# A change to a kernel

A Trainium2 kernel in raw Bass. Each change is traced through the code before it is run; then its result is given, and at the end why.

## The inputs

From the reference program:

~~~python
D_MODEL = 1024
BATCH = 1
SEQ = 512
DEPTH = 1
HEAD_DIM = 64
BRANCH_WIDTH = 8 * HEAD_DIM
RWKV_HEADS = BRANCH_WIDTH // HEAD_DIM
RWKV_WIDTH = BRANCH_WIDTH
RWKV_W_LORA = 64
RWKV_A_LORA = 64
RWKV_G_LORA = 128
RWKV_LN_EPS = 64e-5
NSA_HEADS = BRANCH_WIDTH // HEAD_DIM
NSA_KV_GROUPS = 2
NSA_WIDTH = BRANCH_WIDTH
NSA_KV_WIDTH = NSA_KV_GROUPS * HEAD_DIM
CMP_STRIDE = 16
CMP_LEN = 2 * CMP_STRIDE
CMP_HIDDEN = 256
SEL_BLOCK = 64
SEL_TOPK = 16
SEL_OVERLAP_W = (1.0, 2.0, 2.0, 2.0, 1.0)
SEL_FORCE_SCORE = 1e4
NSA_WINDOW = 512
Q_BLOCK = 128
SWA_HEADS = BRANCH_WIDTH // HEAD_DIM
SWA_KV_HEADS = 2
SWA_WIDTH = BRANCH_WIDTH
SWA_KV_WIDTH = SWA_KV_HEADS * HEAD_DIM
SWA_WINDOW = 128
REL_BUCKETS = 32
REL_MAX_DIST = 1024
FFN_HIDDEN = ((8 * D_MODEL + 3 * 256 - 1) // (3 * 256)) * 256
N_BRANCHES = 3
NORM_EPS = 1e-6
NEG_INF = -1e30
RWKV_COLS = 3 * RWKV_WIDTH + RWKV_W_LORA + RWKV_A_LORA + RWKV_G_LORA
NSA_COLS = NSA_WIDTH + 6 * NSA_KV_WIDTH + 3 * NSA_HEADS
~~~

## The kernel

This version passes the check below. Parts that the changes do not touch are left out, as marked.

~~~python
import numpy as np
import concourse.bass as bass
from concourse import mybir
F32 = mybir.dt.float32
F32R = mybir.dt.float32r
ALU = mybir.AluOpType
ACT = mybir.ActivationFunctionType
AX = mybir.AxisListType
T, D, P = 512, 1024, 128
HD, NH = 64, 8
BW = NH * HD
KC = D // P
# ... lines 13 to 17 left out
NCMP = T // 16 - 1
WIN = 128
C = 64
CH = 256
# ... lines 22 to 98 left out
NPAIR = NF // 2
# ... lines 100 to 103 left out
NRAW, NSPL = 4, 2
# ... lines 105 to 112 left out
RAW1 = NRAW + 2
def down_slot(r):
    q = r % RAW1 if r < 2 * NPAIR else (r - 2 * NPAIR) % NRAW
    return (DN0 + q) % NRAW if q < NRAW else q
def down_loaded(r):
    s = down_slot(r)
    before = sum(LOADS[m] for m in range(s, DN0, NRAW)) if s < NRAW else 0
# ... lines 120 to 127 stand in the diff
    return sum(not is_cmp(m) for m in range(n))
DENSE = [n for n in range(NJ) if not is_cmp(n)]
CMPS = [n for n in range(NJ) if is_cmp(n)]
def slot_of(n):
    return NSPL + 6 if is_cmp(n) else HOME.get(n, group_of(n) % NSPL)
# ... lines 133 to 182 left out
def build(nc, x, w_in, w_branch, w_out, w_gate, w_up, w_down, w2, a2, g2, ck1, ck2, cv1, cv2, sinks, rel_bias,
# ... lines 184 to 196 left out
    MISC = per.take("MISC", [P, 96])
    RINV_AT = per.at
# ... lines 199 to 209 left out
    def at(name, kb, shape, dt=F32):
        return Region(Z + int(kb * KB)).take(name, shape, dt)
# ... lines 212 to 246 left out
    NQ = at("NQ", 110.5, [P, 10, T])
# ... lines 248 to 287 left out
    XTOK = at("XTOK", 24, [P, 4, D])
    XWHI = at("XWHI", 40, [P, 4, 8, P], F32R)
    XWLO = at("XWLO", 56, [P, 4, 8, P], F32R)
    GPM = at("GPM", 16, [P, D])
    OX = at("OX", 88, [P, 2, D])
    X1TOK = at("X1TOK", 96, [P, 4, D])
# ... lines 294 to 297 left out
    SB = at("SB", 88, [P, NPAIR, 3, H2])
    A2HI = at("A2HI", 0, [P, NPAIR, 4, H2], F32R)
    A2LO = at("A2LO", 44, [P, NPAIR, 4, H2], F32R)
    FTG = at("FTG", 121, [P, 2, T])
    GPF = at("GPF", 121, [P, D])
    WX = at("WXHI", 125, [P, 2, T], F32R), at("WXLO", 129, [P, 2, T], F32R)
# ... lines 304 to 311 stand in the diff
    UC = Region(RINV_AT).take("UC", [P, 4, T])
    HOT = at("HOT", 24, [33, 1024])
    TBL = at("TBL", 28, [33, 16])
    VR = at("VR", 29, [8, 1024])
    SNK = MISC[:, 0:8]
# ... lines 317 to 321 left out
    FSS, FSTD, FBIAS, FRINV, FEPS = (MISC[:, a:b] for a, b in ((46, 54), (54, 58), (58, 62), (62, 66), (66, 70)))
    OSS, OSTD, OBIAS, ORINV, XSS, XRINV = (MISC[:, a:b] for a, b in (
# ... lines 324 to 333 left out
    x1_rows = nc.dram_tensor("x1_rows", (T, D), F32, kind="Internal").ap()
# ... lines 335 to 338 left out
    psum = [nc.alloc_psum_tensor(f"ps{n}", [P, T], F32) for n in range(8)]
    DB, R = psum[0:2], psum[2:8]
    DB4 = [DB[0], DB[1], R[0], R[1]]
    def head_cols(n, jj, sink=0):
        w = keys_of(n) + sink
        return slice(w * jj, w * jj + w)
    def out_bank(t, dh):
        return psum[(2, 3, 4, 5, 0, 1, 6, 7)[4 * dh + t]]
    P1, P5, P7, P6 = psum[4:6], psum[6:8], psum[0:2], psum[2:4]
    def down_raw(r):
        s = down_slot(r)
# ... lines 350 to 364 left out
    sem = lambda name: nc.alloc_semaphore(name)
    con_in, x_in, par_in, wsmall_in, hot_in = sem("con_in"), [sem(f"x_in{t}") for t in range(4)], sem("par_in"), sem("wsmall_in"), sem("hot_in")
    tb_in, tbs_in, g2_in, cw2_in, rows_out = sem("tb_in"), sem("tbs_in"), sem("g2_in"), sem("cw2_in"), sem("rows_out")
    w_loaded = [sem(f"w_loaded{s}") for s in range(NRAW)]
    spill_out = [sem(f"spill_out{e}") for e in range(NSTAGE)]
    swq_in, gates_in = sem("swq_in"), [sem(f"gates_in{s}") for s in range(2)]
    w_hi, w_lo, dense_done, dense_evac = sem("w_hi"), sem("w_lo"), sem("dense_done"), sem("dense_evac")
    prow_T, prow_ok, rel_mm, rel_ok, rel_tbl = sem("prow_T"), sem("prow_ok"), sem("rel_mm"), sem("rel_ok"), sem("rel_tbl")
    rel_in = sem("rel_in")
    xT_done, xsq_ok, xlo_ok, xsum_ok = sem("xT_done"), sem("xsq_ok"), sem("xlo_ok"), sem("xsum_ok")
    xhigh_ok = sem("xhigh_ok")
    norm_ss, norm_std, norm_rinv = sem("norm_ss"), sem("norm_std"), sem("norm_rinv")
    mixed_ok, tanh_ok, eps_ok = sem("mixed_ok"), sem("tanh_ok"), sem("eps_ok")
    zmm_done, sig_ok = sem("zmm_done"), sem("sig_ok")
    kk_raw, kk_sq, kk_ss, kk_rinv, kk_bc, kk_ok = (sem(s) for s in (
        "kk_raw", "kk_sq", "kk_ss", "kk_rinv", "kk_bc", "kk_ok"))
    selt_in, selt_ok = sem("selt_in"), sem("selt_ok")
    cum_ok = sem("cum_ok")
    exp_ok, arbk_ok, ag_mm, bkend_ok, vt_T, vt_ok, bkt_T, bkt_ok = (sem(s) for s in (
        "exp_ok", "arbk_ok", "ag_mm", "bkend_ok", "vt_T", "vt_ok", "bkt_T", "bkt_ok"))
    am_ok, g_ok, inv_mm, inv_dve, inv_act = (sem(s) for s in ("am_ok", "g_ok", "inv_mm", "inv_dve", "inv_act"))
    tv_mm, t1_mm, t1_ok, sa_mm, sa_dve, sa_act, s_mm, ys_mm, y_ok, st_ok = (sem(s) for s in (
        "tv_mm", "t1_mm", "t1_ok", "sa_mm", "sa_dve", "sa_act", "s_mm", "ys_mm", "y_ok", "st_ok"))
    gn_mean, gn_c, gn_sq, gn_var, gn_bp, gn_bmm, gn_b, gn_rinv, gn_bc, gn_n, gn_aff, gn_ok = (sem(s) for s in (
        "gn_mean", "gn_c", "gn_sq", "gn_var", "gn_bp", "gn_bmm", "gn_b", "gn_rinv", "gn_bc", "gn_n", "gn_aff", "gn_ok"))
    vtok_T, vtok_ok, gl_ok, gl_T, glt_ok = (sem(s) for s in ("vtok_T", "vtok_ok", "gl_ok", "gl_T", "glt_ok"))
    xf_ok, xhi_ok, xsplit_ok, cmp_read, hg_u, hg_t, hg_ok, kv_mm, kv_ok = (sem(s) for s in (
        "xf_ok", "xhi_ok", "xsplit_ok", "cmp_read", "hg_u", "hg_t", "hg_ok", "kv_mm", "kv_ok"))
    qk_mm, sc_ok, p_exp, rd_ok, p_ok, snk_ok, p_T, pt_dve, pt_act, pv_mm, o_ev = (sem(s) for s in (
        "qk_mm", "sc_ok", "p_exp", "rd_ok", "p_ok", "snk_ok", "p_T", "pt_dve", "pt_act", "pv_mm", "o_ev"))
    zero_ok, hi_piece = sem("zero_ok"), sem("hi_piece")
    split_hi, split_lo = sem("split_hi"), sem("split_lo")
    ohi_ok, olo_ok, gsig_ok, mt_ok, mhi_ok, mlo_ok = (sem(s) for s in (
        "ohi_ok", "olo_ok", "gsig_ok", "mt_ok", "mhi_ok", "mlo_ok"))
    xtok_in, gpm_in, out_t, o_sq, o_bias, o_std, ox_ok = (sem(s) for s in (
        "xtok_in", "gpm_in", "out_t", "o_sq", "o_bias", "o_std", "ox_ok"))
    x1_ok, x1T, x1_sq, h2hi_ok, h2lo_ok, diag_ok = (sem(s) for s in (
        "x1_ok", "x1T", "x1_sq", "h2hi_ok", "h2lo_ok", "diag_ok"))
# ... lines 403 to 410 stand in the diff
        return w_loaded[down_slot(r)] if down_slot(r) < NRAW else raw_in
    def chunked(w, c0, n=P):
        return w.rearrange("(k p) n -> p k n", p=P)[:, :, c0:c0 + n]
    def job_sources(n):
        kind, i, part, _ = JOBS[n]
        every, full = slice(0, P), slice(0, {"cmp": CH, "out": T}.get(kind, P))
        if kind in ("nsa", "swa") and i < 4:
            c = (NSA0 if kind == "nsa" else SWA0) + HD * i
            return [(every, slice(0, HD), chunked(w_in, c, HD)), (every, slice(HD, P), chunked(w_in, c + 4 * HD, HD))]
# ... lines 420 to 425 left out
        if kind == "gate":
            return [(every, full, chunked(w_in, GATE0 + (i % 3) * D + P * (i // 3)))]
# ... lines 428 to 431 left out
        if kind == "branch":
            heads = w_branch[i % 3].rearrange("(g j d) n -> g d j n", g=2, d=HD)
            return [(slice(HD * g, HD * g + HD), full, heads[g][:, :, P * (i // 3):P * (i // 3) + P]) for g in range(2)]
# ... lines 435 to 449 left out
    class Chain:
        def __init__(self, eng, name):
            self.eng, self.sem, self.n = eng, nc.alloc_semaphore(name), 0
        def do(self, ins):
            self.n += 1
            ins.then_inc(self.sem, 1)
        def link(self, ins):
            self.do(ins)
            self.eng.wait_ge(self.sem, self.n)
        def settle(self):
            self.eng.wait_ge(self.sem, self.n)
    selt = con[0:64, CON["selT"]:CON["selT"] + 4 * P].rearrange("h (m p) -> h m p", m=4)
    block = nc.Block()
    with block:
        @block.sync
        def _(sp):
# ... lines 466 to 469 left out
            for n in range(FF0):
                if n == 1:
                    x_tile(3)
                if n == 2:
                    sp.dma_start(HOT[:, :], hot).then_inc(hot_in, 16)
                    sp.dma_start(SNK, bass.AP(sinks.tensor, 0, [[0, P], [1, NH]])).then_inc(hot_in, 16)
                    sp.dma_start(MASK[:, :], con[:, NCONP:NCON]).then_inc(hot_in, 16)
                if n == 3:
                    sp.dma_start(SELT[0][:, :, :], selt).then_inc(selt_in, 16)
                    sp.dma_start(WA[0:64, :], w2).then_inc(wsmall_in, 16)
                    sp.dma_start(WA[64:128, :], a2).then_inc(wsmall_in, 16)
                if n - 4 in SPILLED:
                    sp.wait_ge(dense_evac, group_of(n - 4) + 1)
                    sp.dma_start(spilled[SPILLED.index(n - 4)], stage(n - 4)).then_inc(spill_sem(n - 4), 16)
                if n == ATT_JOB + 3:
                    sp.wait_ge(gn_ok, 4)
                    spilled_before(sp, SW0 + 6)
                    sp.dma_start(SWQ[:, :, :], spilled[0:6].rearrange("b p t -> p b t")).then_inc(swq_in, 16)
                for d in range(GS, KC):
                    if n == MERGE0 + max(1, 3 * (d - 2)):
                        sp.wait_ge(qk_mm, NST)
                        if d >= 5:
                            sp.wait_ge(mt_ok, d - 4)
                        spilled_before(sp, GC0)
                        at0, e0 = 3 * d % 15, 6 + 3 * (d - GS)
                        sp.dma_start(GATES[:, at0:at0 + 3, :], spilled[e0:e0 + 3].rearrange("b p t -> p b t"))\
                            .then_inc(gates_in[(d - GS) % 2], 16)
                if n >= NRAW:
                    sp.wait_ge(w_lo, n - NRAW + 1)
                for part, cols, src in job_sources(n):
                    sp.dma_start(raw_of(n)[part, :, cols], src).then_inc(w_loaded[n % NRAW], 16)
            sp.wait_ge(dense_done, OUT0)
            sp.dma_start(XTOK[:, :, :], x.rearrange("(t p) d -> p t d", p=P)).then_inc(xtok_in, 16)
            sp.dma_start(GPM[:, :], bass.AP(par1.tensor, par1.offset + P * PAR["g_post_mix"], [[0, P], [1, D]])).then_inc(gpm_in, 16)
            wg, wu = (w.rearrange("(k p) n -> p k n", p=P) for w in (w_gate, w_up))
            with sp.Fori(0, NF // 2) as i:
                for u in range(4):
                    n = FF0 + u
                    sp.wait_ge(w_lo, i * 4 + (n - NRAW + 1))
                    sp.dma_start(WRAW[:, n % NRAW, :, :],
                                 (wg, wu)[u % 2][:, :, bass.ds(i * (2 * P) + P * (u // 2), P)])\
                        .then_inc(w_loaded[n % NRAW], 16)
            for r in range(2 * NPAIR):
                s, f = down_slot(r), r // 2 * 2
                if r < NRAW:
                    sp.wait_ge(w_lo, DN0 - NRAW + r + 1)
                elif r < RAW1:
# ... lines 517 to 522 stand in the diff
                else:
                    sp.dma_start(down_raw(r)[:, 0, :], w_down[(f + 1) * P:(f + 2) * P, T:D]).then_inc(raw_sem(r), 16)
                if r == RAW1:
                    sp.dma_start(GPF[:, :], bass.AP(par1.tensor, par1.offset + P * PAR["g_post_ffn"], [[0, P], [1, D]]))\
                        .then_inc(gpm_in, 16)
# ... lines 528 to 534 stand in the diff
                    .then_inc(raw_sem(r), 16)
            sp.wait_ge(dense_done, DN0 + 2 * NPAIR + 4)
            sp.wait_ge(x1_moved, 16)
# ... lines 538 to 544 stand in the diff
            sp.wait_ge(out_stored, 128)
        @block.gpsimd
        def _(pool):
            pool.memset(TBL[:, :], NEG).then_inc(rel_tbl, 1)
            pool.wait_ge(rel_tbl, 1)
            pool.dma_start(TBL[0:32, :], rel_bias).then_inc(rel_in, 16)
            def lo_part(n, chunks):
                hi, lo = split_of(n)
                return pool.tensor_tensor(lo[:, 0:chunks, :], WRAW[:, n % NRAW, 0:chunks, :],
                                          hi[:, 0:chunks, :].bitcast(F32), ALU.subtract)
            def hi_part(n, k0, k1):
                return pool.tensor_copy(WHI[:, slot_of(n), k0:k1, :], WRAW[:, n % NRAW, k0:k1, :])
            def whole_tile(n):
                if n in POOL_HI:
                    pool.wait_ge(w_loaded[n % NRAW], loaded_value(n))
                    pool.wait_ge(dense_done, slot_free(n))
                    hi_part(n, 0, width_of(n)).then_inc(w_hi, 1)
                pool.wait_ge(w_hi, n + 1)
# ... lines 563 to 566 left out
            def split_upto(count):
                while split["at"] < min(count, int(_ends[TAIL0 - NS0 - 1])):
# ... lines 569 to 578 left out
                    else:
                        hi.then_inc(w_hi, 1)
                        pool.wait_ge(w_hi, n + 1)
                    lo = pool.tensor_tensor(WLO[:, slot_of(n), k:k + 2, :], WRAW[:, n % NRAW, k:k + 2, :],
                                            WHI[:, slot_of(n), k:k + 2, :].bitcast(F32), ALU.subtract)
# ... lines 584 to 624 left out
            for u in range(4):
                if u == 2:
                    pool.wait_ge(xtok_in, 16)
                    for n in range(8):
                        t, cols = n // 2, slice(T * (n % 2), T * (n % 2) + T)
                        pool.wait_ge(ox_ok, n + 1)
                        pool.tensor_tensor(X1TOK[:, t, cols], OX[:, t % 2, cols], XTOK[:, t, cols], ALU.add).then_inc(x1_ok, 1)
                pool.wait_ge(w_hi, FF0 + u + 1)
                lo_part(FF0 + u, 8).then_inc(w_lo, 1)
            with pool.Fori(0, NF // 2 - 1) as i:
# ... lines 635 to 647 stand in the diff
            act.dma_start(PRAW[0:NPAR1, 0, :], par1).then_inc(par_in, 16)
            act.dma_start(PRAW[0:NPAR2, 1, :], par2).then_inc(par_in, 16)
            act.wait_ge(eps_ok, 1)
            act.activation(MISC[:, 70:72], EPSC, ACT.Sqrt)
            def hi_part(n):
# ... lines 653 to 655 left out
                if n in (2, TAIL0):
                    act.wait_ge(w_hi, n)
                act.activation(split_of(n)[0][:, 0:width_of(n), :], WRAW[:, n % NRAW, 0:width_of(n), :],
                               ACT.Copy).then_inc(w_hi, 1)
# ... lines 660 to 673 left out
            act.activation(XRINV, XSS, ACT.Sqrt, scale=1.0 / D, bias=EPSC[:, 0:1]).then_inc(norm_std, 1)
            def x_high(kv):
                act.wait_ge(xf_ok, 4 * kv + 4)
                act.activation(XHI[kv][:, :, :], XF[kv][:, :, :], ACT.Copy).then_inc(xhi_ok, 1)
            for n in range(2, NS0):
# ... lines 679 to 684 left out
                if n == AT["rwkv", 5, 0]:
                    act.wait_ge(selt_in, 16)
                    act.activation(SELR[0][:, :, :], SELT[0][:, :, :], ACT.Copy).then_inc(selt_ok, 1)
                    act.wait_ge(hot_in, 48)
                    act.activation(SELW[:, :], mask("sel"), ACT.Copy).then_inc(selt_ok, 1)
                    act.activation(BONR[:, :], bones, ACT.Copy).then_inc(selt_ok, 1)
# ... lines 691 to 785 left out
            for m in range(4):
                act.wait_ge(gn_n, m + 1)
                act.activation(TMP[:, m, :], TMP[:, m, :], ACT.Identity, scale=par("ln_w", m),
                               bias=par("ln_b", m)).then_inc(gn_aff, 1)
# ... lines 790 to 809 left out
            def exps(n):
# ... lines 811 to 819 left out
                for g in range(2):
                    act.wait_ge(sc_ok, 2 * n + g + 1)
                    for jj in range(len(j)):
                        u, cols = len(j) * g + jj, head_cols(n, jj, kind == "swa")
                        last = act.activation(EB[:, n % 3, g, cols], EB[:, n % 3, g, cols], ACT.Exp, scale=-1.0,
                                              bias=st[:, 0, u:u + 1], accum_out=st[:, 1, u:u + 1])
# ... lines 826 to 882 left out
            def out_stats(t):
# ... lines 884 to 891 left out
                act.activation(OSTD[:, t:t + 1], OSS[:, 4 + t:5 + t], ACT.Sqrt, scale=1.0 / D,
                               bias=OBIAS[:, t:t + 1]).then_inc(o_std, 1)
# ... lines 894 to 913 left out
            act.activation(XRINV, XSS, ACT.Sqrt, scale=1.0 / D, bias=EPSC[:, 0:1]).then_inc(norm_std, 1)
            hi_part(FF0 + 2)
            hi_part(FF0 + 3)
            act.dma_start(x1_rows.rearrange("(t p) d -> p t d", p=P), X1TOK[:, :, :]).then_inc(x1_moved, 16)
# ... lines 918 to 920 left out
            def hidden_high(i):
                act.wait_ge(sa_ok, 4 * i + 3)
                act.activation(SAHI[:, i, :, :], SA[:, i, :, :], ACT.Copy).then_inc(s_hi, 1)
            def pair_high(r):
                act.wait_ge(t_ok, r // 2 * 3 + r % 2 + 2)
                if r >= 4:
                    act.wait_ge(dense_done, DN0 + r - 3)
                elif r:
                    act.wait_ge(dense_done, DN0 - (r == 1))
                act.activation(down_split(r)[0], down_raw(r), ACT.Copy).then_inc(w_hi, 1)
            def keep_t2(i):
                if i == 0:
                    act.wait_ge(dense_done, DN0)
                act.activation(T2S[:, i, :], down_raw(2 * i + 1)[:, 0, :], ACT.Copy).then_inc(kept_ok, 1)
            def second_high(i):
                act.wait_ge(dense_done, DN0 + 2 * i + 2)
                act.wait_ge(sa_ok, 4 * i + 4)
                act.activation(A2HI[:, i, 0:3, :], SB[:, i, :, :], ACT.Copy).then_inc(s_hi, 1)
            for i in range(NPAIR):
# ... lines 940 to 944 left out
                    hi_part(FF0 + 4 * i + 3)
                if last:
                    pair_high(0)
                else:
                    hi_part(FF0 + 4 * i + 4)
# ... lines 950 to 965 stand in the diff
                if i < 4:
                    act.wait_ge(dense_done, DN0 + r - 3)
                else:
                    act.wait_ge(dense_done, DN0 + 2 * NPAIR + i - 3)
# ... lines 970 to 1019 stand in the diff
            link, do = chain.link, chain.do
            state = {"evac": 0}
            def evac_rinv(n, dst):
                dve.wait_ge(dense_done, n + 1)
                return dve.tensor_tensor(dst, DB[group_of(n) % 2][:, :], RINV[:, :], ALU.mult)
            def evac(n):
# ... lines 1026 to 1029 left out
                if kind in ("nsa", "swa") and i < 4:
                    dst = NQ[:, i, :] if kind == "nsa" else stage(n)
                    dve.wait_ge(dense_done, n + 1)
                    ins = dve.scalar_tensor_tensor(out=dst, in0=DB[group_of(n) % 2][:, :], scalar=HD ** -0.5,
# ... lines 1034 to 1041 left out
            def gelu():
                dve.wait_ge(cmp_read, 1)
                link(dve.tensor_tensor(HT[:, :, :], HG[:, :, :], HG[:, :, :], ALU.mult))
                link(dve.tensor_scalar(HT[:, :, :], HT[:, :, :], 0.044715, 1.0, ALU.mult, ALU.add))
                dve.tensor_tensor(HT[:, :, :], HT[:, :, :], HG[:, :, :], ALU.mult).then_inc(hg_u, 1)
            def gelu_end():
                dve.wait_ge(hg_t, 1)
                link(dve.scalar_tensor_tensor(out=HG[:, :, :], in0=HT[:, :, :], scalar=1.0, in1=HG[:, :, :],
                                              op0=ALU.add, op1=ALU.mult))
                dve.tensor_scalar(HG[:, :, :], HG[:, :, :], 0.5, None, ALU.mult).then_inc(hg_ok, 1)
            def compress_in(kv, quarter):
# ... lines 1053 to 1055 left out
                p = slice(64 * g, 64 * g + 64)
                src = NQ[p, 4 + kv, :]
                v = bass.AP(src.tensor, src.offset + l, [list(src.ap[0]), [2, 16], [16, NCMP]])
                dve.tensor_tensor(XF[kv][64 * l:64 * l + 64, :, g * NCMP:(g + 1) * NCMP], v,
                                  pe[p, :, l:l + 1].broadcast_to([64, 16, NCMP]), ALU.add).then_inc(xf_ok, 1)
            def compress_low(kv):
                dve.wait_ge(xhi_ok, kv + 1)
                dve.tensor_tensor(XLO[kv][:, :, :], XF[kv][:, :, :], XHI[kv][:, :, :].bitcast(F32), ALU.subtract)\
# ... lines 1064 to 1440 left out
            for d in range(KC):
                gates = GATES[:, 3 * d % 15:3 * d % 15 + 3, :]
                for b in range(3):
                    dve.wait_ge(gsig_ok, 3 * d + b + 1)
                    dve.wait_ge(dense_done, n + 1)
                    if b == 0:
                        if d >= 2:
                            dve.wait_ge(mhi_ok, d - 1)
                        ins = dve.tensor_tensor(MT[:, d % 2, :], DB[group_of(n) % 2][:, :], gates[:, 0, :], ALU.mult)
                    else:
                        ins = dve.tensor_tensor(DSH2[:, b - 1, :], DB[group_of(n) % 2][:, :], gates[:, b, :], ALU.mult)
                    ins.then_inc(dense_evac, 1)
                    dve.wait_ge(dense_evac, group_of(n) + 1)
                    if b:
                        ins = dve.tensor_tensor(MT[:, d % 2, :], MT[:, d % 2, :], DSH2[:, b - 1, :], ALU.add)
                        if b == 1:
                            link(ins)
# ... lines 1458 to 1464 left out
            dve.wait_ge(o_sq, 4)
            dve.tensor_scalar(OBIAS, OSS[:, 0:4], 1.0 / D, EPS, ALU.mult, ALU.add).then_inc(o_bias, 1)
            dve.wait_ge(gpm_in, 16)
            def x_out(t):
                dve.wait_ge(o_std, t + 1)
                link(dve.reciprocal(ORINV[:, t:t + 1], OSTD[:, t:t + 1]))
                for dh in range(2):
                    if t >= 2:
                        dve.wait_ge(x1_ok, 2 * (t - 2) + dh + 1)
                    cols = slice(T * dh, T * dh + T)
                    dve.scalar_tensor_tensor(out=OX[:, t % 2, cols], in0=out_bank(t, dh)[:, :], scalar=ORINV[:, t:t + 1],
                                             in1=GPM[:, cols], op0=ALU.mult, op1=ALU.mult).then_inc(ox_ok, 1)
            def h2_low(h):
                for k in range(KC):
                    dve.wait_ge(h2hi_ok, 8 * h + 2 * (k // 2) + 2)
                    cols = slice(256 * h, 256 * h + 256)
                    dve.scalar_tensor_tensor(out=HLO[:, k, cols], in0=x1_block(h, k), scalar=par("g_pre_ffn", k),
                                             in1=HHI[:, k, cols].bitcast(F32), op0=ALU.mult, op1=ALU.subtract).then_inc(h2lo_ok, 1)
# ... lines 1483 to 1489 left out
            link(dve.reciprocal(XRINV, XRINV))
# ... lines 1491 to 1494 left out
            dve.wait_ge(norm_rinv, 1)
            dve.wait_ge(x1_sq, 4)
            dve.tensor_scalar(FEPS, XSS, EPS / D, EPS * EPS, ALU.mult, ALU.add)
            def halves(ap):
                return ap.rearrange("p (h n) -> p h n", h=2)
# ... lines 1500 to 1509 stand in the diff
                    dve.wait_ge(x1_moved, 16)
                dst = SA[:, i, 0:4:3, :] if f == 0 else SB[:, i, 0:3:2, :]
                dve.tensor_tensor(dst, halves(SQ[:, f, :]), halves(DB4[2 * f + 1][:, :]), ALU.mult).then_inc(ff_hid, 1)
            def hidden_sums(i):
                dve.wait_ge(ff_hid, 2 * i + 2)
                dve.tensor_tensor(SA[:, i, 1, :], SA[:, i, 3, :], SB[:, i, 2, :], ALU.add).then_inc(sa_ok, 1)
                dve.wait_ge(sa_ok, 4 * i + 1)
                dve.tensor_tensor(SA[:, i, 2, :], SA[:, i, 1, :], SA[:, i, 0, :], ALU.subtract).then_inc(sa_ok, 1)
                dve.tensor_tensor(SA[:, i, 3, :], SA[:, i, 0, :], SA[:, i, 3, :], ALU.subtract).then_inc(sa_ok, 1)
                dve.wait_ge(sa_ok, 4 * i + 3)
                dve.tensor_tensor(SB[:, i, 1, :], SB[:, i, 0, :], SA[:, i, 2, :], ALU.subtract).then_inc(sa_ok, 1)
            def hidden_low(i):
                dve.wait_ge(s_hi, i + 1)
                dve.wait_ge(sa_ok, 4 * i + 4)
                dve.tensor_tensor(SALO[:, i, :, :], SA[:, i, :, :], SAHI[:, i, :, :].bitcast(F32), ALU.subtract).then_inc(s_lo, 1)
            def weight_sums(i):
                x, y = down_raw(2 * i), down_raw(2 * i + 1)
                for r in (2 * i, 2 * i + 1):
                    dve.wait_ge(raw_sem(r), down_loaded(r))
                dve.tensor_tensor(y[:, 1, :], y[:, 0, :], x[:, 1, :], ALU.subtract).then_inc(t_ok, 1)
                dve.wait_ge(t_ok, 3 * i + 1)
                dve.tensor_tensor(x[:, 1, :], x[:, 1, :], x[:, 0, :], ALU.subtract).then_inc(t_ok, 1)
                dve.wait_ge(t_ok, 3 * i + 2)
                dve.tensor_tensor(y[:, 0, :], y[:, 0, :], x[:, 1, :], ALU.subtract).then_inc(t_ok, 1)
# ... lines 1534 to 1541 stand in the diff
                dve.tensor_tensor(A2LO[:, i, 0:3, :], SB[:, i, :, :], A2HI[:, i, 0:3, :].bitcast(F32), ALU.subtract)\
                   .then_inc(s_lo, 1)
            for i in range(NPAIR):
# ... lines 1545 to 1567 stand in the diff
                dve.wait_ge(kept_ok, i + 1)
                dve.tensor_tensor(T2S[:, i, :], down_raw(r)[:, 0, :], T2S[:, i, :], ALU.subtract).then_inc(t_ok, 1)
            def direct_low(i):
                hi, lo = down_split(2 * NPAIR + i)
                dve.wait_ge(w_hi, DN0 + 2 * (NPAIR + i) + 1)
                dve.wait_ge(t_ok, 3 * NPAIR + i + 1)
# ... lines 1574 to 1580 stand in the diff
                direct_low(i)
                sum_low(i)
            dve.wait_ge(p_full, 2)
            for a in range(2):
                dve.wait_ge(kept_ok, NPAIR + a + 1)
                dve.tensor_tensor(UC[:, a, :], P6[a][:, :], UC[:, a, :], ALU.add).then_inc(uc_ok, 1)
            dve.wait_ge(p_full, 3)
            for a in range(2):
                dve.wait_ge(uc_ok, a + 1)
                dve.tensor_tensor(UC[:, 2 + a, :], P7[a][:, :], UC[:, a, :], ALU.add).then_inc(uc_ok, 1)
            dve.wait_ge(dense_done, DN0 + 2 * NPAIR)
            for a in range(2):
                dve.wait_ge(uc_ok, 3 + a)
                dve.tensor_tensor(UC[:, 2 + a, :], P5[a][:, :], UC[:, 2 + a, :], ALU.add).then_inc(uc_ok, 1)
            for i in range(2, NPAIR):
# ... lines 1596 to 1630 stand in the diff
            def rhs(n, k):
                kind, i, part, _ = JOBS[n]
                if kind == "cmp":
                    kv, c = i, 4 * part + k
                    return XHI[kv][:, c, :], XLO[kv][:, c, :]
# ... lines 1636 to 1643 left out
            def cmp_product(n, k, hi, lo, start, stop):
                kv = JOBS[n][1]
                dst, cols = R[4][0:2 * NCMP, CH * kv:CH * kv + CH], slice(2 * k, 2 * k + 2)
                whi, wlo = (w[:, cols, :].rearrange("p k n -> p (k n)") for w in split_of(n))
                pe.matmul(dst, hi, whi, start=start, stop=False)
                pe.matmul(dst, lo, whi, start=False, stop=False)
                return pe.matmul(dst, hi, wlo, start=False, stop=stop)
# ... lines 1651 to 1657 left out
            def steps(count):
                for _ in range(count):
# ... lines 1660 to 1662 left out
                    if k == 0:
                        pe.wait_ge(*((w_lo, n + 1) if kind == "cmp" else (w_hi, n + 1)))
# ... lines 1665 to 1673 left out
                    else:
                        order = products_of(n)
                        first_low = min(a for a, (which, _) in enumerate(order) if which == "low")
                        whi, wlo = split_of(n)
# ... lines 1678 to 1761 left out
            for cp in range(4):
# ... lines 1763 to 1793 left out
                for c in range(2):
                    for m in range(4):
                        j, cols = 4 * c + m, slice((4 * c + m) * C, (4 * c + m + 1) * C)
# ... lines 1797 to 1849 left out
                for c in range(2):
                    g = 2 * cp + c
                    pe.wait_ge(st_ok, g + 1)
                    for m in range(4):
                        cols = slice(m * C, (m + 1) * C)
# ... lines 1855 to 2037 left out
            def out_product(dst, j, kk, t, start, stop):
                k, cols = 2 * (j % 4) + kk, slice(t * P, (t + 1) * P)
                whi, wlo = (w.rearrange("p k n -> p (k n)")[:, T * kk:T * kk + T] for w in split_of(OUT0 + j))
# ... lines 2041 to 2049 left out
            for kk in range(2):
                whi = split_of(OUT0)[0].rearrange("p k n -> p (k n)")[:, T * kk:T * kk + T]
                for t in range(4):
                    cols = slice(t * P, (t + 1) * P)
# ... lines 2054 to 2056 left out
            for kk in range(2):
                wlo = split_of(OUT0)[1].rearrange("p k n -> p (k n)")[:, T * kk:T * kk + T]
# ... lines 2059 to 2083 left out
            def first_half_tile(u, h, chunks=range(KC)):
                hi, lo = split_of(FF0 + u)
                cols = slice(256 * h, 256 * h + 256)
# ... lines 2087 to 2102 left out
            pe.wait_ge(x1_ok, 6)
# ... lines 2104 to 2106 left out
            pe.wait_ge(x1_ok, 8)
# ... lines 2108 to 2120 left out
            def half_product(dst, ahi, alo, whi, wlo, tiles, start, stop):
                for t in tiles:
                    cols = slice(t * P, (t + 1) * P)
                    pe.matmul(dst[t][:, :], ahi[:, cols], whi, start=start, stop=False, skip_group_check=True)
                    pe.matmul(dst[t][:, :], alo[:, cols], whi, start=False, stop=False, skip_group_check=True)
                    last = pe.matmul(dst[t][:, :], ahi[:, cols], wlo, start=False, stop=stop, skip_group_check=True)
                return last
            def first_pass(i, dst, operand, r, half):
                (whi, wlo), start, stop = down_split(r), i == 0, i == NPAIR - 1
                return half_product(dst, SAHI[:, i, operand, :], SALO[:, i, operand, :], whi[:, half, :], wlo[:, half, :],
                                    range(2), start, stop)
            for i in range(NPAIR):
                pe.wait_ge(s_lo, i + 1)
                pe.wait_ge(x_lo, 2 * i + 1)
                last = first_pass(i, P1, 0, 2 * i, 0)
                if i == NPAIR - 1:
                    last.then_inc(p_full, 1)
                    pe.wait_ge(x_lo, 2 * i + 2)
                    first_pass(i, P6, 2, 2 * i + 1, 0).then_inc(p_full, 1)
                    first_pass(i, P7, 3, 2 * i + 1, 1).then_inc(p_full, 1)
                    first_pass(i, P5, 1, 2 * i, 1).then_inc(dense_done, 2)
                    continue
                first_pass(i, P5, 1, 2 * i, 1).then_inc(dense_done, 1)
                if i == 0:
                    pe.wait_ge(ff_hid, NF - 1)
                pe.wait_ge(x_lo, 2 * i + 2)
                first_pass(i, P7, 3, 2 * i + 1, 1)
                if i == 0:
                    pe.wait_ge(ff_hid, NF)
# ... lines 2150 to 2161 stand in the diff
                if i == 0:
                    pe.wait_ge(kept_ok, NPAIR + 2)
                second_pass(i, P1, 0)
                if i == 0:
                    pe.wait_ge(uc_ok, 4)
                pe.wait_ge(x_lo, 2 * (NPAIR + i) + 2)
                second_pass(i, P7, 2).then_inc(v_done, 1)
                if i == 0:
                    pe.wait_ge(uc_ok, 6)
                second_pass(i, P5, 1).then_inc(dense_done, 1)
# ... lines 2172 to 2183 stand in the diff
def kernel(**inputs):
    import concourse.bacc as bacc
    from concourse.bass_utils import run_bass_kernel_spmd
    a = {name: np.asarray(value) for name, value in inputs.items()}
    one = lambda name: a[name][0]
# ... lines 2189 to 2204 left out
    out = nc.dram_tensor("out_0", (T, D), F32, kind="ExternalOutput").ap()
    build(nc, *args, out)
    r = run_bass_kernel_spmd(nc, [arrays], core_ids=[0])
    return r.results[0]["out_0"].reshape(1, T, D)
~~~

## The check

Each version is built for the chip and then run in the instruction-level simulator with its race detector on. The run must end, and the outputs must be finite and agree with the reference within bounds. A version can fail by a data race, a semaphore race, a deadlock, NaN or inf, wrong values, a read of memory that it has not written, or a refusal by the build. The simulator fills memory that was never written with NaN and refuses most reads of bytes that still belong to an earlier tile.

## Change 1, to the kernel above

~~~diff
--- before.py
+++ after.py
@@ -120,8 +120,9 @@
     if s >= NRAW:
         return 32 * sum(down_slot(m) == s for m in range(r + 1))
     return 16 * (before + sum(down_slot(m) == s for m in range(r + 1)))
-A2_POOL = 8
-LATE = 3
+EARLY = 4
+LATE = 4
+NV = 3
 def is_cmp(n):
     return JOBS[n][0] == "cmp"
 def group_of(n):
@@ -304,8 +305,8 @@
     T2S = Region(Z - 32 * KB).take("T2S", [P, NPAIR, T])
     HX = Region(Z - 10 * KB).take("HXHI", [P, 2, T], F32R), Region(Z - 6 * KB).take("HXLO", [P, 2, T], F32R)
     FSQ = Region(Z - 2 * KB).take("FSQ", [P, T])
-    VWHI = at("VWHI", 88, [P, 4, T], F32R)
-    VWLO = at("VWLO", 96, [P, 4, T], F32R)
+    VWHI = at("VWHI", 88, [P, NV, T], F32R)
+    VWLO = at("VWLO", 94, [P, NV, T], F32R)
     X1B = at("X1B", 0, [P, 4, D])
     OTOK = Region(Z - 32 * KB).take("OTOK", [P, 4, D])
     RAWX = Region(RINV_AT).take("RAWX", [P, 2, 2, T])
@@ -403,8 +404,7 @@
     ff_gate, ff_sig, ff_x, ff_hid, sa_ok, s_hi, s_lo = (sem(s) for s in (
         "ff_gate", "ff_sig", "ff_x", "ff_hid", "sa_ok", "s_hi", "s_lo"))
     x1_moved, raw_in = sem("x1_moved"), sem("raw_in")
-    t_ok, kept_ok, a2_pool = (sem(s) for s in (
-        "t_ok", "kept_ok", "a2_pool"))
+    t_ok, kept_ok = sem("t_ok"), sem("kept_ok")
     p_full, v_done, uc_ok, x_lo = sem("p_full"), sem("v_done"), sem("uc_ok"), sem("x_lo")
     fin_dve, out_stored = sem("fin_dve"), sem("out_stored")
     def raw_sem(r):
@@ -517,6 +517,8 @@
                     sp.wait_ge(ff_hid, NF)
                 else:
                     sp.wait_ge(x_lo, r - RAW1 + 1)
+                    if r % 2:
+                        sp.wait_ge(kept_ok, (r - RAW1) // 2 + 1)
                 if r % 2 == 0:
                     sp.dma_start(down_raw(r), w_down[f * P:(f + 1) * P, :].rearrange("p (h n) -> p h n", h=2))\
                         .then_inc(raw_sem(r), 16)
@@ -528,7 +530,9 @@
             for i in range(NPAIR):
                 r, f = 2 * NPAIR + i, 2 * i + 1
                 if i < NRAW:
-                    sp.wait_ge(x_lo, max(m for m in range(2 * NPAIR) if down_slot(m) == down_slot(r)) + 1)
+                    held = max(m for m in range(2 * NPAIR) if down_slot(m) == down_slot(r))
+                    sp.wait_ge(x_lo, held + 1)
+                    sp.wait_ge(kept_ok, (held + 1) // 2)
                 else:
                     sp.wait_ge(x_lo, 2 * (NPAIR + i - NRAW) + 1)
                 sp.dma_start(down_raw(r), w_down[f * P:(f + 1) * P, :].rearrange("p (h n) -> p h n", h=2))\
@@ -538,7 +542,7 @@
             sp.dma_start(X1B[:, :, :], x1_rows.rearrange("(t p) d -> p t d", p=P)).then_inc(x1_moved, 16)
             for j, t in enumerate((2, 3, 0, 1)):
                 for dh in range(2):
-                    sp.wait_ge(*((fin_dve, j + 1) if dh else (x1_ok, 8 + j + 1)))
+                    sp.wait_ge(fin_dve, 2 * j + dh + 1)
                     cols = slice(T * dh, T * dh + T)
                     sp.dma_start(out.rearrange("(t p) d -> p t d", p=P)[:, t, cols], OTOK[:, t, cols])\
                         .then_inc(out_stored, 16)
@@ -635,13 +639,6 @@
                 for u in range(4, 8):
                     pool.wait_ge(w_hi, i * 4 + (FF0 + u + 1))
                     lo_part(FF0 + u, 8).then_inc(w_lo, 1)
-            for i in range(A2_POOL, NPAIR):
-                pool.wait_ge(s_hi, NPAIR + i + 1)
-                pool.tensor_tensor(A2LO[:, i, 0:3, :], SB[:, i, :, :], A2HI[:, i, 0:3, :].bitcast(F32), ALU.subtract).then_inc(a2_pool, 1)
-            pool.wait_ge(x1_moved, 32)
-            for j, t in enumerate((2, 3, 0, 1)):
-                pool.wait_ge(ox_ok, 8 + 2 * j + 1)
-                pool.tensor_tensor(OTOK[:, t, 0:T], OTOK[:, t, 0:T], X1B[:, t, 0:T], ALU.add).then_inc(x1_ok, 1)
         @block.scalar
         def _(act):
             act.dma_start(CONP[:, :], con[:, 0:NCONP]).then_inc(con_in, 16)
@@ -950,16 +947,19 @@
                 gate_sigmoid(i, 1)
                 if last:
                     pair_high(1)
+                    pair_high(2)
+                    pair_high(3)
+                    keep_t2(0)
                 else:
                     hi_part(FF0 + 4 * i + 5)
                 hidden_high(i)
-            for i in range(NPAIR):
-                if i:
-                    pair_high(2 * i)
-                    pair_high(2 * i + 1)
+            keep_t2(1)
+            for i in range(2, NPAIR):
+                pair_high(2 * i)
+                pair_high(2 * i + 1)
                 keep_t2(i)
-                if i >= 3:
-                    second_high(i - 3)
+                if i % 2 and i >= 3:
+                    second_high((i - 3) // 2)
             def direct_high(i):
                 r = 2 * NPAIR + i
                 act.wait_ge(raw_sem(r), down_loaded(r))
@@ -970,50 +970,47 @@
                 act.activation(down_split(r)[0], down_raw(r), ACT.Copy).then_inc(w_hi, 1)
             def sum_high(i):
                 act.wait_ge(t_ok, 3 * NPAIR + i + 1)
-                if i >= 4:
-                    act.wait_ge(v_done, i - 3)
+                if i >= NV:
+                    act.wait_ge(v_done, i - NV + 1)
                 elif i == 0:
-                    act.wait_ge(s_lo, NPAIR + 6)
-                act.activation(VWHI[:, i % 4, :], T2S[:, i, :], ACT.Copy).then_inc(w_hi, 1)
+                    act.wait_ge(s_lo, NPAIR + EARLY)
+                act.activation(VWHI[:, i % NV, :], T2S[:, i, :], ACT.Copy).then_inc(w_hi, 1)
             def square(src, col):
                 act.activation(FSQ[:, :], src, ACT.Square, accum_out=FSS[:, col:col + 1]).then_inc(o_sq, 1)
-            direct_high(0)
-            sum_high(0)
-            second_high(8)
-            direct_high(1)
-            sum_high(1)
-            second_high(9)
+            for i in range(2):
+                direct_high(i)
+                sum_high(i)
             act.wait_ge(p_full, 1)
             for a in range(2):
                 act.activation(UC[:, a, :], P1[a][:, :], ACT.Copy).then_inc(kept_ok, 1)
-            second_high(10)
             for i in range(2, NPAIR):
                 direct_high(i)
                 sum_high(i)
+                if i + 2 < NPAIR:
+                    second_high(i + 2)
                 if i == 4:
                     for a in range(2):
                         act.wait_ge(uc_ok, 5 + a)
-                        if a:
-                            act.wait_ge(o_sq, 8 + a)
+                        act.wait_ge(o_sq, 8 + a)
                         square(UC[:, 2 + a, :], 2 + a)
-            for j, t in enumerate((2, 3, 0, 1)):
-                if t >= 2:
-                    act.wait_ge(uc_ok, 6 + t - 1)
-                    act.wait_ge(o_sq, 8 + 2 + j)
-                    square(OTOK[:, t, 0:T], 4 + t)
-                else:
-                    if t == 0:
-                        for a in range(2):
-                            act.wait_ge(uc_ok, 6 + 3 + a)
-                            act.wait_ge(o_sq, 8 + 4 + a)
-                            square(UC[:, a, :], a)
-                    act.wait_ge(p_full, 3 + 3 + t)
-                    act.wait_ge(o_sq, 8 + 6 + t)
-                    square(P1[t][:, :], 4 + t)
-                act.wait_ge(o_sq, 8 + (3, 4, 7, 8)[j])
-                act.wait_ge(o_bias, 1 + 1 + j // 2)
+            def row_std(t, bias, count):
+                act.wait_ge(o_sq, 8 + count)
+                act.wait_ge(o_bias, bias)
                 act.activation(FSTD[:, t:t + 1], FSS[:, 4 + t:5 + t], ACT.Sqrt, scale=1.0 / D,
                                bias=FBIAS[:, t:t + 1]).then_inc(o_std, 1)
+            for a in range(2):
+                act.wait_ge(uc_ok, 6 + a + 1)
+                act.wait_ge(o_sq, 8 + 2 + a)
+                square(OTOK[:, 2 + a, T:D], 6 + a)
+                row_std(2 + a, 2, 3 + a)
+            for a in range(2):
+                act.wait_ge(uc_ok, 8 + a + 1)
+                act.wait_ge(o_sq, 8 + 4 + 2 * a)
+                square(UC[:, a, :], a)
+                act.wait_ge(p_full, 6 + 2 * a)
+                act.wait_ge(o_sq, 8 + 5 + 2 * a)
+                square(P1[a][:, :], 4 + a)
+                row_std(a, 3 + a, 6 + 2 * a)
         @block.vector
         def _(dve):
             chain = Chain(dve, "dve_chain")
@@ -1500,10 +1497,11 @@
             def gate_of(i, f):
                 dve.wait_ge(dense_done, FF0 + 4 * i + 2 * f + 1)
                 dve.tensor_tensor(FTG[:, f, :], DB4[2 * f][:, :], RINV[:, :], ALU.mult).then_inc(ff_gate, 1)
-            def hidden(i, f):
+            def gated(i, f):
                 dve.wait_ge(ff_sig, 2 * i + f + 1)
                 dve.wait_ge(ff_gate, 2 * i + f + 1)
                 dve.tensor_tensor(SQ[:, f, :], SQ[:, f, :], FTG[:, f, :], ALU.mult).then_inc(ff_x, 1)
+            def hidden(i, f):
                 dve.wait_ge(ff_x, 2 * i + f + 1)
                 dve.wait_ge(dense_done, FF0 + 4 * i + 2 * f + 2)
                 if (i, f) == (2, 1):
@@ -1534,8 +1532,6 @@
             def pair_low(r):
                 hi, lo = down_split(r)
                 dve.wait_ge(w_hi, DN0 + r + 1)
-                if r % 2:
-                    dve.wait_ge(kept_ok, r // 2 + 1)
                 dve.tensor_tensor(lo, down_raw(r), hi.bitcast(F32), ALU.subtract).then_inc(x_lo, 1)
             def second_low(i):
                 dve.wait_ge(s_hi, NPAIR + i + 1)
@@ -1545,23 +1541,30 @@
                 gate_of(i, 0)
                 if i:
                     hidden_low(i - 1)
+                gated(i, 0)
                 hidden(i, 0)
                 if i == NPAIR - 1:
                     weight_sums(0)
                     pair_low(0)
                 gate_of(i, 1)
+                gated(i, 1)
+                if i == NPAIR - 1:
+                    pair_low(1)
+                    weight_sums(1)
                 hidden(i, 1)
+                if i == NPAIR - 1:
+                    pair_low(2)
+                    pair_low(3)
                 hidden_sums(i)
+            weight_sums(2)
             hidden_low(NPAIR - 1)
-            pair_low(1)
-            weight_sums(1)
-            for i in range(1, NPAIR):
+            for i in range(2, NPAIR):
                 if i + 1 < NPAIR:
                     weight_sums(i + 1)
                 pair_low(2 * i)
                 pair_low(2 * i + 1)
-                if i >= 3:
-                    second_low(i - 3)
+                if i % 2 and i >= 3:
+                    second_low((i - 3) // 2)
             def fourth_sum(i):
                 r = 2 * NPAIR + i
                 dve.wait_ge(raw_sem(r), down_loaded(r))
@@ -1574,7 +1577,7 @@
                 dve.tensor_tensor(lo, down_raw(2 * NPAIR + i), hi.bitcast(F32), ALU.subtract).then_inc(x_lo, 1)
             def sum_low(i):
                 dve.wait_ge(w_hi, DN0 + 2 * (NPAIR + i) + 2)
-                dve.tensor_tensor(VWLO[:, i % 4, :], T2S[:, i, :], VWHI[:, i % 4, :].bitcast(F32), ALU.subtract).then_inc(x_lo, 1)
+                dve.tensor_tensor(VWLO[:, i % NV, :], T2S[:, i, :], VWHI[:, i % NV, :].bitcast(F32), ALU.subtract).then_inc(x_lo, 1)
             fourth_sum(0)
             fourth_sum(1)
             for i in range(2):
@@ -1596,35 +1599,45 @@
                 fourth_sum(i)
                 direct_low(i)
                 sum_low(i)
-            dve.wait_ge(o_sq, 8 + 2)
-            dve.scalar_tensor_tensor(out=FBIAS[:, 2:4], in0=FSS[:, 2:4], scalar=1.0 / D, in1=FEPS[:, 2:4],
-                                     op0=ALU.mult, op1=ALU.add).then_inc(o_bias, 1)
-            dve.wait_ge(gpm_in, 32)
+                if i + 2 < NPAIR:
+                    second_low(i + 2)
+                if i == 6:
+                    dve.wait_ge(o_sq, 8 + 2)
+                    dve.scalar_tensor_tensor(out=FBIAS[:, 2:4], in0=FSS[:, 2:4], scalar=1.0 / D, in1=FEPS[:, 2:4],
+                                             op0=ALU.mult, op1=ALU.add).then_inc(o_bias, 1)
+                    dve.wait_ge(gpm_in, 32)
+                    for a in range(2):
+                        dve.tensor_tensor(UC[:, 2 + a, :], UC[:, 2 + a, :], GPF[:, T:D], ALU.mult).then_inc(ox_ok, 1)
+            def final_row(j, t):
+                dve.wait_ge(o_std, 4 + j + 1)
+                link(dve.reciprocal(FRINV[:, t:t + 1], FSTD[:, t:t + 1]))
+                dve.wait_ge(ox_ok, 8 + (3, 4, 6, 8)[j])
+                for dh in range(2):
+                    cols = slice(T * dh, T * dh + T)
+                    src = UC[:, t, :] if t >= 2 and dh else OTOK[:, t, cols]
+                    dve.scalar_tensor_tensor(out=OTOK[:, t, cols], in0=src, scalar=FRINV[:, t:t + 1], in1=X1B[:, t, cols],
+                                             op0=ALU.mult, op1=ALU.add).then_inc(fin_dve, 1)
             dve.wait_ge(x1_moved, 32)
             dve.wait_ge(x_lo, 4 * NPAIR)
             dve.wait_ge(p_full, 3 + 1)
             for a in range(2):
-                dve.tensor_tensor(OTOK[:, 2 + a, 0:T], P7[a][:, :], UC[:, a, :], ALU.add).then_inc(uc_ok, 1)
-            def final_rows(j, t):
-                dve.wait_ge(o_std, 4 + j + 1)
-                link(dve.reciprocal(FRINV[:, t:t + 1], FSTD[:, t:t + 1]))
-                for dh in range(2):
-                    cols = slice(T * dh, T * dh + T)
-                    src = (OTOK[:, t, 0:T] if t >= 2 else P1[t][:, :]) if dh == 0 else UC[:, t, :]
-                    dve.scalar_tensor_tensor(out=OTOK[:, t, cols], in0=src, scalar=FRINV[:, t:t + 1],
-                                             in1=GPF[:, cols], op0=ALU.mult, op1=ALU.mult).then_inc(ox_ok, 1)
-                dve.wait_ge(ox_ok, 8 + 2 * j + 2)
-                dve.tensor_tensor(OTOK[:, t, T:D], OTOK[:, t, T:D], X1B[:, t, T:D], ALU.add).then_inc(fin_dve, 1)
-            final_rows(0, 2)
-            final_rows(1, 3)
-            dve.wait_ge(p_full, 3 + 2)
+                dve.tensor_tensor(OTOK[:, 2 + a, T:D], P7[a][:, :], UC[:, a, :], ALU.add).then_inc(uc_ok, 1)
             for a in range(2):
+                dve.wait_ge(uc_ok, 6 + a + 1)
+                dve.tensor_tensor(OTOK[:, 2 + a, 0:T], OTOK[:, 2 + a, T:D], GPF[:, 0:T], ALU.mult).then_inc(ox_ok, 1)
+            final_row(0, 2)
+            final_row(1, 3)
+            for a in range(2):
+                dve.wait_ge(p_full, 5 + 2 * a)
                 dve.tensor_tensor(UC[:, a, :], P5[a][:, :], UC[:, a, :], ALU.add).then_inc(uc_ok, 1)
-            dve.wait_ge(o_sq, 8 + 6)
-            dve.scalar_tensor_tensor(out=FBIAS[:, 0:2], in0=FSS[:, 0:2], scalar=1.0 / D, in1=FEPS[:, 0:2],
-                                     op0=ALU.mult, op1=ALU.add).then_inc(o_bias, 1)
-            final_rows(2, 0)
-            final_rows(3, 1)
+                dve.wait_ge(uc_ok, 8 + a + 1)
+                dve.tensor_tensor(OTOK[:, a, T:D], UC[:, a, :], GPF[:, T:D], ALU.mult).then_inc(ox_ok, 1)
+                dve.wait_ge(o_sq, 8 + 5 + 2 * a)
+                dve.scalar_tensor_tensor(out=FBIAS[:, a:a + 1], in0=FSS[:, a:a + 1], scalar=1.0 / D, in1=FEPS[:, a:a + 1],
+                                         op0=ALU.mult, op1=ALU.add).then_inc(o_bias, 1)
+                dve.wait_ge(o_sq, 8 + 6 + 2 * a)
+                dve.tensor_tensor(OTOK[:, a, 0:T], P1[a][:, :], GPF[:, 0:T], ALU.mult).then_inc(ox_ok, 1)
+                final_row(2 + a, a)
         @block.tensor
         def _(pe):
             dense = {"n": 0, "k": 0}
@@ -2150,12 +2163,12 @@
                 first_pass(i, P6, 2, 2 * i + 1, 0).then_inc(dense_done, 1)
             def second_pass(i, dst, operand, tiles=range(2)):
                 if operand == 2:
-                    whi, wlo = VWHI[:, i % 4, :], VWLO[:, i % 4, :]
+                    whi, wlo = VWHI[:, i % NV, :], VWLO[:, i % NV, :]
                 else:
                     whi, wlo = (w[:, operand, :] for w in down_split(2 * NPAIR + i))
                 return half_product(dst, A2HI[:, i, operand, :], A2LO[:, i, operand, :], whi, wlo, tiles, False, i == NPAIR - 1)
             def second_ready(i):
-                pe.wait_ge(*((s_lo, NPAIR + i + 1) if i < A2_POOL else (a2_pool, i - A2_POOL + 1)))
+                pe.wait_ge(s_lo, NPAIR + i + 1)
                 pe.wait_ge(x_lo, 2 * (NPAIR + i) + 1)
             for i in range(NPAIR - LATE):
                 second_ready(i)
@@ -2172,12 +2185,11 @@
             for i in range(NPAIR - LATE, NPAIR):
                 second_ready(i)
                 pe.wait_ge(x_lo, 2 * (NPAIR + i) + 2)
-                last = second_pass(i, P7, 2)
-            last.then_inc(p_full, 1)
-            for i in range(NPAIR - LATE, NPAIR):
-                last = second_pass(i, P5, 1)
-            last.then_inc(p_full, 1)
+                second_pass(i, P7, 2).then_inc(*((v_done, 1) if i < NPAIR - 1 else (p_full, 1)))
             for t in range(2):
+                for i in range(NPAIR - LATE, NPAIR):
+                    last = second_pass(i, P5, 1, [t])
+                last.then_inc(p_full, 1)
                 for i in range(NPAIR - LATE, NPAIR):
                     last = second_pass(i, P1, 0, [t])
                 last.then_inc(p_full, 1)
~~~

### Trace

1. Hunks in order.
   - Constants: A2_POOL goes, EARLY=4, LATE 3→4, NV=3.
   - VWHI/VWLO shrink to 3 slots, VWLO moves to 94 KB. Semaphore `a2_pool` goes.
   - sync: odd reloads and the fourth-operand loads gain `kept_ok` waits; output stores wait on `fin_dve` alone.
   - gpsimd: the A2LO tail and the OTOK+X1B add go.
   - scalar: pair_high(2), (3), keep_t2(0) now precede hidden_high(10); second_high is re-spread; squares and row_std are rewritten.
   - vector: hidden is split into gated/hidden, pair_low loses its `kept_ok` wait, second_low is re-spread, the ending is rewritten.
   - tensor: VW index modulo NV, second_ready, late order.

2. Sizes. FFN_HIDDEN = 11·256 = 2816, so NF=22 and NPAIR=11. SB spans 88 to 121 KB, 3 KB a pair. VWHI is 88–94 and VWLO 94–100, exactly SB[0..3]. sum_high(0) waits `s_lo, NPAIR + EARLY` = 15. Vector issues second_low at i=3,5,7,9 for 0,1,2,3, so 15 means those four reads are over, and each waited for its `s_hi`. SB[4] starts at 100. The overlay closes byte for byte.

3. Are all second parts made? In the tails, `if i + 2 < NPAIR` gives i=2..8, pairs 4..10, in the same order on both engines. With 0..3 that is eleven. `pe.wait_ge(s_lo, NPAIR + i + 1)` therefore has its producer on vector, replacing `a2_pool`. second_high(i) waits `dense_done, DN0 + 2 * i + 2`, the count after first pass i.

4. Does removing `kept_ok` from pair_low expose the raw halves that keep_t2 reads? Slots repeat every 6 up to r=21, parity preserved. Sync's r=7 waits x_lo 2 and kept_ok 1 (keep_t2(0), which reads r=1); r=9 waits kept_ok 2; r=21 waits x_lo 16 and kept_ok 8 (keep_t2(7), r=15). For r=22..25, held is 18,19,20,21, so kept_ok is 9,10,10,11; r=19 needs 10 and r=21 needs 11. Later i wait on direct_low(i-4).

   The other overlay is UC on RAWX. Slot 5, last held by r=17, covers UC[2] and UC[3]; vector writes UC[2] only after `kept_ok, NPAIR+a+1`, counted after keep_t2(8) on the one producer. UC[0..1] lie on slot 4, which keep_t2 never reads, and p_full 1 follows pair_low(20). Every removed edge has a successor.

5. Last gate/up trip, possible cycle? Scalar: gate_sigmoid(10,1), pair_high(1) (t_ok 3, dense_done DN0-1), pair_high(2), (3) (t_ok 5, 6; DN0), keep_t2(0), hidden_high(10). Vector: weight_sums(0), pair_low(0), gate_of, gated, pair_low(1), weight_sums(1), hidden(10,1), pair_low(2), (3), hidden_sums(10).
   - pair_low(1) needs pair_high(1), whose t_ok 3 comes from the earlier weight_sums(0).
   - weight_sums(1) needs r=2,3, gated by w_lo DN0-1 and DN0 from gpsimd.
   - pair_high(2) and (3) precede hidden_high, so vector reaches hidden_sums and sa_ok 43.
   - dense_done DN0 needs PE's last up tile. Its waits stand in lines left out, but the old hidden(10,1) already waited for that count.
   
   weight_sums(2) needs raw r=4,5, which wait `ff_hid, NF`, issued before it. keep_t2(1) reads after pair_high(3) waited t_ok 6. No cycle shows.

6. Middle of the first-pass loop: weight_sums(i+1) needs load 2i+3, hence x_lo 2i-2 and kept_ok i-1. For i=3 that is load 9, x_lo 4, kept_ok 2; for i=9, load 21, kept_ok 8. All come from earlier trips. raw_in asks 32, 64, 96, each met only when both loads of a pair landed, since r=10 waits x_lo 5.

7. LATE=4 against four weight slots. Early passes 0..6 increment dense_done seven times. direct_high(10) waits DN0+22+7, the seventh, pass 6, whose P5 product is the last read of that slot. Passes 7..10 keep four slots until the end. X1B over A2HI[0..3] waits DN0+26, passes 0..3, still reachable.

8. NV=3: sum_high(3) waits v_done 1, sum_high(9) v_done 7, sum_high(10) v_done 8. The eighth is the late P7 of i=7, needing only x_lo 38 and 37 and s_lo 19, all made before trip 10. VWLO follows through w_hi.

9. p_full: 1–3 first passes, 4 at late P7 i=10, then 5 P5[0], 6 P1[0], 7 P5[1], 8 P1[1]. Vector asks 4, 5, 7; scalar 6, 8. Banks: P1=4,5, P5=6,7, P7=0,1. While vector reads bank 6 PE writes 4, 7 or 5; scalar reads 4 while PE writes 7, 5. Vector reads P1[a] only after o_sq 14 or 16, which scalar's square of that bank raises. No bank × quadrant is shared between engines at once.

10. Ending counters. o_sq stands at 8: UC squares give 9,10; OTOK squares 11,12; then 13 (UC0), 14 (P1[0]), 15, 16. row_std asks 11,12,14,16. o_bias goes 1→2 (trip 6), 3, 4; row_std asks 2,2,3,4. ox_ok: 9,10 (UC), 11,12, 13,14, 15,16; final_row asks 11,12,14,16. o_std asks 5,6,7,8. fin_dve gives two per row; sync asks 1..8 in the same row order.

    Could vector and scalar meet in a cycle? o_bias 3 needs o_sq 13, needing uc_ok 9 only. Scalar's next square needs p_full 6 only. At trip 6 vector waits o_sq 10; scalar raises it after its trip 4, which needs uc_ok 6 and pass 0, both past. No cycle.

11. Overwrites. The UC[2+a] scaling waits o_sq 10, after both squares; GPF lands on FTG only after ff_hid 22. OTOK[2+a, T:D] holds a raw sum; final_row overwrites it after o_std (scalar read over) and ox_ok 11 or 12 (vector read over). OTOK lies on T2S[0..7]; `x_lo, 4 * NPAIR` comes first. UC[a] is summed in place after uc_ok 8, whose earlier reads are complete.

12. Values. Row 2+a: FSS column 6+a from (P7+UC), column 2+a from UC[2+a]; each half times GPF, times FRINV, plus X1B: the old formula reassociated. New operands are SBUF or a single PSUM tensor on vector, legal by the Trainium skill's PSUM rule.

13. Weighing: the riskiest new access is the reload of an odd raw half after x_lo no longer implies keep_t2; `sp.wait_ge(kept_ok, (r - RAW1) // 2 + 1)` closes it. No printed line gives a fault. The forecast is that the version passes, with residual risk in unprinted lines.

Verdict before the run: it passes the check (chance of passing: 86 in 100).

### Result

The version passed the check. It also gave the right result on a Trainium2 chip.

## Why change 1 passed

A near version failed with a data race:

~~~text
PsumBankConflict: PSUM bank conflict (core 0): DVE READ(ps4) and the earlier Activation READ(ps4) both use PSUM bank 4, partitions 0-31, and nothing orders them: the earlier instruction is Activation instruction #637 and engine DVE is only synchronized with Activation instructions through #636.
Prior Instruction I-2751 : ACT Activation wait:S[o_sq]>=13 out=[dt.float32@FSQ_163_set:[[512, 128], [1, 512]], dt.float32@MISC_51_set+50:[[96, 128], [1, 1]]] in=[dt.float32@ps4_set:[[512, 128], [1, 512]], 0, 1, 0] func=ActivationFunctionType.Square  update:S[o_sq]++1
[cut]
~~~

From that version to this one:

~~~diff
--- before.py
+++ after.py
@@ -1636,5 +1636,5 @@
                 dve.scalar_tensor_tensor(out=FBIAS[:, a:a + 1], in0=FSS[:, a:a + 1], scalar=1.0 / D, in1=FEPS[:, a:a + 1],
                                          op0=ALU.mult, op1=ALU.add).then_inc(o_bias, 1)
-                dve.wait_ge(p_full, 6 + 2 * a)
+                dve.wait_ge(o_sq, 8 + 6 + 2 * a)
                 dve.tensor_tensor(OTOK[:, a, 0:T], P1[a][:, :], GPF[:, 0:T], ALU.mult).then_inc(ox_ok, 1)
                 final_row(2 + a, a)
~~~

The easiest place to break is the new ending, where scalar and vector both read `P1[a]`. Scalar runs `square(P1[a][:, :], 4 + a)` and vector multiplies `P1[a][:, :]` by `GPF[:, 0:T]`. P1 is `psum[4:6]`, so for a = 0 both use bank 4 on all its partitions.

In the near version vector waited `p_full, 6 + 2 * a`, the same count scalar waits on. That orders each engine after PE, but not one reader after the other. The message names this pair: a DVE read of ps4 and Activation instruction #637 (I-2751), a Square with `wait:S[o_sq]>=13`, matching `act.wait_ge(o_sq, 8 + 5 + 2 * a)` at a = 0. Vector was synchronized only through #636.

The passing line is `dve.wait_ge(o_sq, 8 + 6 + 2 * a)`. From 8, the squares give 9, 10 (UC[2], UC[3]), 11, 12 (OTOK), 13 (UC[0]), 14 (P1[0]), 15, 16. So 14 and 16 are raised by the completed square of that same bank, which itself follows `p_full` 6 or 8; the PE order is kept.

The rule is in the message and on the Trainium skill's PSUM page: two engines may not access one bank × quadrant together, reads against reads included. The near version was not run on a chip.

The trace in hindsight. The forecast was right. Step 9 decided it: vector reads P1[a] only after o_sq 14 or 16. Step 13 ranked the odd raw reload as riskiest; that edge does close.

Step 10 has false words, none of which changes its conclusion. "needing uc_ok 9 only": that square also waits o_sq 12 and stands behind `row_std(3)`, which needs o_bias 2. "needs p_full 6 only": it also waits o_sq 13. "needs uc_ok 6 and pass 0": trip 4's `sum_high(4)` also waits v_done 2, from pass 1. All come earlier, so no cycle arises.

Step 5 rested partly on left-out PE waits, and steps 2 and 10 on unprinted sizes and the starting count 8. The pass settles those doubts for the check; the chip result was right too.

To carry over. When a rewritten ending makes two engines read the same PSUM bank, check that one waits for the other's completed read, not merely for the matmul that filled the bank.
